# Transformer stack with two attention branches, expert routing and gated delta layer

A Trainium2 kernel in Tile, and a series of changes to it. Each change is traced through the code, then its result is given.

The kernel carries 256 tokens of width 1024 through two attention branches, a routed mixture of 32 experts, a gated delta-rule layer, a block attention layer and two feed-forward layers. Weights stream by `nc.sync.dma_start` through a ring of eight buffers; dense layers split operands into high and low `F32R` parts and sum three products in PSUM. The `psum` pool has the tags "mm", "sc" and "tp" with two slots each. In the delta-rule layer, `lockstep` advances two `chunks` generators in turn, one step up to each `yield`, so that the work of two head pairs interleaves in code order. The framework records each tile's reads and writes, places the semaphores from them, and frees a slot after its tile's last access.

## The inputs

The reference program's inputs, by name, type and shape:

~~~text
x: float32 [1, 256, 1024]
norm_mix_g: float32 [1024]
w_in: float32 [1024, 7424]
b_gate: float32 [2, 1024]
qn_a: float32 [3, 64]
kn_a: float32 [3, 64]
qn_b: float32 [64]
kn_b: float32 [64]
w_proj_a: float32 [512, 1024]
w_proj_b: float32 [512, 1024]
w_out: float32 [1024, 1024]
norm_ffn_g: float32 [1024]
w_router: float32 [1024, 32]
b_router: float32 [32]
w_gate_up: float32 [32, 1024, 2048]
b_gate_up: float32 [32, 2048]
w_down: float32 [32, 1024, 1024]
b_down: float32 [32, 1024]
a_w_in_2: float32 [1, 1024, 4112]
a_conv_2: float32 [1, 4, 3072]
a_a_log_2: float32 [1, 8]
a_dt_bias_2: float32 [1, 8]
a_norm_g_2: float32 [1, 128]
a_w_out_2: float32 [1, 1024, 1024]
b_w_qkv_2: float32 [1, 1024, 3072]
b_w_out_2: float32 [1, 1024, 1024]
c_w_in_2: float32 [0, 1024, 6144]
c_gn_g_2: float32 [0, 2048]
c_w_out_2: float32 [0, 2048, 1024]
f_w13_2: float32 [2, 1024, 5632]
f_w2_2: float32 [2, 2816, 1024]
ln1_g_2: float32 [2, 1024]
ln1_b_2: float32 [2, 1024]
ln2_g_2: float32 [2, 1024]
ln2_b_2: float32 [2, 1024]
~~~

## The kernel

This version passes the check below. Parts that the changes do not touch are left out, as marked.

~~~python
import math
from contextlib import ExitStack
import numpy as np
import concourse.bass as bass
import concourse.tile as tile
from concourse import mybir
from concourse.bass import ds
from concourse._compat import with_exitstack
F32 = mybir.dt.float32
F32R = mybir.dt.float32r
I32 = mybir.dt.int32
U32 = mybir.dt.uint32
AF = mybir.ActivationFunctionType
OP = mybir.AluOpType
AX = mybir.AxisListType
D = 1024
S = 256
NE = 32
NEG = -1e30
RING = 8
ALPHA = (2 * 2) ** 0.25
def bcast(ap, n):
    return bass.AP(tensor=ap.tensor, offset=ap.offset, ap=[[0, n]] + [list(x) for x in ap.ap])
class Ring:
    def __init__(self, nc, pool, plan, depth):
        self.nc, self.pool, self.plan, self.depth = nc, pool, plan, depth
        self.tiles, self.at, self.freed = [], 0, 0
    def _load(self):
        i = len(self.tiles)
        if i >= len(self.plan):
            return
        shape, parts = self.plan[i]
        t = self.pool.tile([128, 2048], F32, name="ring")
# ... lines 34 to 39 left out
        for dst, src in parts:
            self.nc.sync.dma_start(dst(v), src)
        self.tiles.append(v)
    def prime(self):
        while len(self.tiles) < min(self.depth, len(self.plan)):
            self._load()
    def get(self):
        v = self.tiles[self.at]
        self.tiles[self.at] = None if False else v
        self.at += 1
        return v
    def free(self):
        self.freed += 1
        self._load()
def lockstep(*gens):
    gens = list(gens)
    while gens:
        gens = [g for g in gens if next(g, 0) is None]
@with_exitstack
def kernel_body(ctx: ExitStack, tc: tile.TileContext, a, out):
    nc = tc.nc
    P = nc.NUM_PARTITIONS
    cst = ctx.enter_context(tc.tile_pool(name="cst", bufs=1))
    ringp = ctx.enter_context(tc.tile_pool(name="ringp", bufs=RING))
    split = ctx.enter_context(tc.tile_pool(name="split", bufs=3))
    psum = ctx.enter_context(tc.tile_pool(name="psum", bufs=2, space=bass.MemoryType.PSUM))
    plan = []
    same = lambda v: v
    def cols(w, k0, nk, c0, n):
        return w[k0 * 128:(k0 + nk) * 128, c0:c0 + n].rearrange("(k p) c -> p k c", p=128)
    w_in = a["w_in"]
    def plan_cols(w, c0, n=512, nk=8, per=4):
        for k in range(0, nk, per):
            plan.append(((per, n), [(same, cols(w, k, per, c0, n))]))
    plan_cols(w_in, 4608)
    plan_cols(w_in, 5120, 256, 8, 8)
    for hp in range(4):
        for g in range(3):
            for k in range(0, 8, 4):
                plan.append(((4, 384), [(same, cols(w_in, k, 4, (hp * 3 + g) * 384, 384))]))
    plan_cols(w_in, 5376)
    plan_cols(w_in, 5376 + 512)
# ... lines 82 to 90 left out
    for e in range(0, NE, 2):
        for f in (e, e + 1):
            for k in range(8):
                plan.append(((2048,), [(same, a["w_gate_up"][f, k * 128:(k + 1) * 128, :])]))
        for k in range(0, 8, 2):
            for f in (e, e + 1):
                plan.append(((2, 1024), [(same, cols(a["w_down"][f], k, 2, 0, 1024))]))
    Z0 = 3 * D
    ZG = ((Z0 + 672, 368), (Z0, 336), (Z0 + 336, 336))
# ... lines 100 to 107 left out
    def plan_ffn(i):
        w13, w2 = a["f_w13"][i], a["f_w2"][i]
        for j in range(11):
            plan_cols(w13, j * 256, 256, 8, 8)
            plan_cols(w13, 2816 + j * 256, 256, 8, 8)
        plan_cols(w2, 0, 1024, 22, 2)
# ... lines 114 to 121 left out
    def const(name, shape, src, eng=nc.scalar):
        t = cst.tile(shape, F32, name=name)
        eng.dma_start(t, src)
        return t
    b1 = ctx.enter_context(ExitStack())
    res = b1.enter_context(tc.tile_pool(name="res1", bufs=1))
    wk = b1.enter_context(tc.tile_pool(name="wk1", bufs=2))
    xp = wk.tile([128, 2, D], F32, name="big8", bufs=1)
# ... lines 130 to 133 left out
    maskA = res.tile([128, 2, 512], F32)
    nc.scalar.dma_start(maskA, a["c_mask_a"].rearrange("(t p) k -> p t k", p=128))
    rope_a = res.tile([128, 2, 3, 16], F32)
    nc.scalar.dma_start(rope_a[:, :, 0:2, :], a["c_rope_a"].rearrange("(t p) (c d) -> p t c d", p=128, c=2))
    rope_b = res.tile([128, 2, 2, 64], F32)
    nc.scalar.dma_start(rope_b, a["c_rope_b"].rearrange("(t p) (c d) -> p t c d", p=128, c=2))
    gqk_a = res.tile([128, 2, 3, 64], F32)
    nc.scalar.dma_start(gqk_a[:, 0], bcast(a["qn_a"], 128))
    nc.scalar.dma_start(gqk_a[:, 1], bcast(a["kn_a"], 128))
    gqk_b = res.tile([128, 2, 64], F32)
# ... lines 144 to 147 left out
    ones = cst.tile([128, 128], F32)
# ... lines 149 to 153 left out
    mhalf = cst.tile([128, 32], F32)
    nc.gpsimd.memset(mhalf, -0.5)
    def rsqrt(dst, src, scale, eps):
        n = dst.shape[-1]
        nc.gpsimd.tensor_scalar(dst, src, scale, eps, op0=OP.mult, op1=OP.add)
        nc.gpsimd.tensor_tensor(dst, dst, mhalf[:, :n], op=OP.pow)
    def f32(ap):
        return ap.bitcast(F32)
    class Halves:
        def __init__(self, n_tiles, unit, ahead=2):
            self.left, self.unit, self.ahead = n_tiles, unit, ahead
            self.q, self.cur, self.pos = [], None, 0
        def _emit(self):
# ... lines 167 to 174 left out
            wh = split.tile([128, 1024], F32R, name="wh")
            wl = split.tile([128, 1024], F32R, name="wl")
# ... lines 177 to 188 left out
            return True
        def get(self):
            while len(self.q) <= self.ahead and self._emit():
                pass
            return self.q.pop(0)
    def dense_tok(ps, xh, xl, hv, nk, n, unit, k0=0, first=True, last=True):
        for k in range(nk):
            if k % unit == 0:
                wh, wl = hv.get()
            for t in range(2):
                hs = xh[:, k0 + k, t * 128:(t + 1) * 128]
                ls = xl[:, k0 + k, t * 128:(t + 1) * 128]
                u = k % unit
                o = ps[:, t, :n]
                nc.tensor.matmul(o, hs, wh[:, u], start=first and k == 0, stop=False)
                nc.tensor.matmul(o, hs, wl[:, u], start=False, stop=False)
                nc.tensor.matmul(o, ls, wh[:, u], start=False, stop=last and k == nk - 1)
    def transposed(dst_fn, src, nd, evac):
        for k in range(0, nd, 2):
            pt = psum.tile([128, 2, 256], F32, name="tp")
            for kk in range(2):
                for t in range(2):
                    nc.tensor.transpose(pt[:, kk, t * 128:(t + 1) * 128],
                                        src[:, t, (k + kk) * 128:(k + kk + 1) * 128], ident)
            evac(k, pt)
    ss = wk.tile([128, 24], F32, name="ss")
    sq = wk.tile([128, 2, 512], F32, name="sq", bufs=1)
    hT_h = res.tile([128, 8, S], F32R)
    hT_l = res.tile([128, 8, S], F32R)
    rs = wk.tile([128, 24], F32, name="rs")
# ... lines 219 to 224 left out
    def evac_h(k, pt):
        for kk in range(2):
            nc.scalar.activation(hT_h[:, k + kk], pt[:, kk], AF.Copy, scale=g_mix[:, k + kk:k + kk + 1])
            nc.vector.scalar_tensor_tensor(hT_l[:, k + kk], pt[:, kk], g_mix[:, k + kk:k + kk + 1],
                                           f32(hT_h[:, k + kk]), op0=OP.mult, op1=OP.subtract)
    transposed(None, hx, 8, evac_h)
    def qk_a(ps, which, dstT):
        q = wk.tile([128, 2, 6, 64], F32, name="qn")
        gain = gqk_a[:, which, :, None, :].to_broadcast([128, 3, 2, 64])
        n = 384
        sqt = wk.tile([128, 2, 512], F32, name="sq", bufs=1)
        nc.scalar.activation(sqt[:, :, :n], ps[:, :, :n], AF.Square)
        s_ = wk.tile([128, 24], F32, name="ss")
        r_ = wk.tile([128, 24], F32, name="rs")
# ... lines 239 to 247 left out
        tmp = wk.tile([128, 2, 6, 16], F32, name="rtmp")
# ... lines 249 to 254 left out
        for g0, ng in ((0, 2), (2, 1)):
            pt = psum.tile([128, 2, 256], F32, name="tp")
# ... lines 257 to 261 left out
    def qk_b(ps, which, dstT, nh):
        q = wk.tile([128, 2, 8, 64], F32, name="tmp4")[:, :, :nh]
        n, nb = nh * 64, nh // 2
        sqt = wk.tile([128, 2, 512], F32, name="sq", bufs=1)
        nc.scalar.activation(sqt[:, :, :n], ps[:, :, :n], AF.Square)
        s_ = wk.tile([128, 24], F32, name="ss")
        r_ = wk.tile([128, 24], F32, name="rs")
# ... lines 269 to 277 left out
        tmp = wk.tile([128, 2, 8, 64], F32, name="tmp4")[:, :, :nh]
# ... lines 279 to 287 left out
        for b0 in range(0, nb, 2):
            pt = psum.tile([128, 2, 256], F32, name="tp")
# ... lines 290 to 295 left out
    oA_h = res.tile([128, 4, S], F32R)
    oA_l = res.tile([128, 4, S], F32R)
    oB_h = res.tile([128, 4, S], F32R)
    oB_l = res.tile([128, 4, S], F32R)
    QA, KA, VA = {}, {}, {}
    def att_a(hp):
        q, k, v = QA[hp], KA[hp], VA[hp]
        Pm, PT = {}, {}
        def scores(h, t):
            sc = psum.tile([128, 512], F32, name="sc")
# ... lines 306 to 311 left out
            pm = wk.tile([128, 512], F32, name="pm", bufs=4)
            mx = wk.tile([128, 4], F32, name="mx", bufs=4)
# ... lines 314 to 320 left out
        def flip(h):
            pt = wk.tile([128, 8, 128], F32, name="pt")
            for half in range(2):
                tp = psum.tile([128, 4, 128], F32, name="tp")
# ... lines 325 to 333 left out
        def pv(h, o):
            pt = PT[h]
            oo = o[64 * h:64 * h + 64]
            vs = lambda g, t: v[:, t, g, 64 * h:64 * h + 64]
            pq = pt.rearrange("p (b t) k -> p b (t k)", t=2)
            nc.tensor.matmul(oo, vs(0, 0), pq[:, 0], start=True, stop=False, skip_group_check=True)
            nc.tensor.matmul(oo, vs(0, 1), pq[:, 1], start=False, stop=False, skip_group_check=True)
            for g in (1, 2):
                for t in range(2):
                    nc.tensor.matmul(oo[:, t * 128:(t + 1) * 128], vs(g, t), pt[:, 2 + 2 * g + t],
                                     start=False, stop=(g == 2), skip_group_check=True)
# ... lines 345 to 350 left out
        o = psum.tile([128, 256], F32, name="sc")
# ... lines 352 to 355 left out
    def att_b(b):
        Pm, PT = {}, {}
        def scores(x):
            sc = psum.tile([128, 2, 256], F32, name="sc")
# ... lines 360 to 362 left out
            pm = wk.tile([128, 2, 256], F32, name="pm", bufs=4)
            mx = wk.tile([128, 8], F32, name="mxb", bufs=4)
# ... lines 365 to 373 left out
        def flip(x):
            tp = psum.tile([128, 2, 256], F32, name="tp")
            for kt in range(2):
                for t in range(2):
                    nc.tensor.transpose(tp[:, kt, t * 128:(t + 1) * 128], Pm[x][:, t, kt * 128:(kt + 1) * 128], ident)
            pt = wk.tile([128, 8, 128], F32, name="pt")[:, :4].rearrange("p (a b) c -> p a (b c)", a=2)
            nc.vector.tensor_copy(pt, tp)
            PT[x] = pt
# ... lines 382 to 385 left out
        o = psum.tile([128, 256], F32, name="sc")
# ... lines 387 to 392 left out
    qB = res.tile([128, 4, S], F32)
    kB = res.tile([128, 1, S], F32)
    vB = res.tile([128, 2, 128], F32)
    ps = psum.tile([128, 2, 512], F32, name="mm")
    dense_tok(ps, hT_h, hT_l, Halves(2, 2), 8, 512, 2)
    qk_b(ps, 0, qB, 8)
    ps = psum.tile([128, 2, 512], F32, name="mm")
# ... lines 400 to 403 left out
    for hp in range(4):
        QA[hp] = wk.tile([128, 3, S], F32, name="qa")
        KA[hp] = wk.tile([128, 3, S], F32, name="ka")
        VA[hp] = wk.tile([128, 2, 3, 128], F32, name="va")
        for g in range(3):
            ps = psum.tile([128, 2, 512], F32, name="mm")
# ... lines 410 to 416 left out
    gb = wk.tile([128, 2, D], F32, name="big8", bufs=1)
    nc.gpsimd.dma_start(gb.rearrange("p a b -> p (a b)"), bcast(a["b_gate"], 128))
    acc = cst.tile([128, 2, D], F32)
    merged = acc
    sig = {}
    def gates(br):
        hv = Halves(4, 2)
        for c in range(2):
            ps = psum.tile([128, 2, 512], F32, name="mm")
            dense_tok(ps, hT_h, hT_l, hv, 8, 512, 2)
            sig[c] = wk.tile([128, 2, 512], F32, name="tmp4")
            nc.vector.tensor_tensor(sig[c], ps, gb[:, br, None, c * 512:(c + 1) * 512].to_broadcast([128, 2, 512]),
                                    op=OP.add)
            nc.scalar.activation(sig[c], sig[c], AF.Sigmoid)
    def branch(br, oh, ol):
        hv = Halves(2, 2)
        for c in range(2):
            ps = psum.tile([128, 2, 512], F32, name="mm")
            dense_tok(ps, oh, ol, hv, 4, 512, 2)
            m = merged[:, :, c * 512:(c + 1) * 512]
            if br == 0:
                nc.vector.tensor_tensor(m, ps, sig[c], op=OP.mult)
            else:
                nc.vector.tensor_tensor(sig[c], ps, sig[c], op=OP.mult)
                nc.vector.tensor_tensor(m, m, sig[c], op=OP.add)
# ... lines 442 to 446 left out
    def evac_m(k, pt):
        for kk in range(2):
            nat = pt[:, kk].rearrange("p (r j i) -> p i j r", r=4, j=4)
            v = lambda t: t[:, k + kk].rearrange("p (i j r) -> p i j r", j=4, r=4)
            nc.scalar.activation(v(mT_h), nat, AF.Copy)
            nc.vector.tensor_tensor(v(mT_l), nat, v(f32(mT_h)), op=OP.subtract)
    transposed(None, merged, 8, evac_m)
    xn = wk.tile([128, 2, D], F32, name="big8", bufs=1)
    nc.scalar.dma_start(xn, a["x"].rearrange("(t p) d -> p t d", p=128))
    hv = Halves(4, 2)
    for c in range(2):
        ps = psum.tile([128, 2, 512], F32, name="mm")
        dense_tok(ps, mT_h, mT_l, hv, 8, 512, 2)
        s_ = slice(c * 512, (c + 1) * 512)
        nc.vector.tensor_tensor(acc[:, :, s_], ps, xn[:, :, s_], op=OP.add)
    b1.close()
    b2 = ctx.enter_context(ExitStack())
    mres = b2.enter_context(tc.tile_pool(name="mres", bufs=1))
    mp = b2.enter_context(tc.tile_pool(name="mp", bufs=2))
    g_ffn_row = mres.tile([128, D], F32)
    nc.gpsimd.dma_start(g_ffn_row, bcast(a["norm_ffn_row"], 128))
    bgu = mres.tile([128, NE * 16], F32)
    nc.gpsimd.dma_start(bgu, a["b_gate_up"])
    b_down = mres.tile([NE, D], F32)
    nc.gpsimd.dma_start(b_down, a["b_down"])
    x1T = mp.tile([128, 8, S], F32, name="big8", bufs=1)
    def evac_x1(k, pt):
        nc.scalar.activation(x1T[:, k:k + 2], pt, AF.Copy)
    transposed(None, acc, 8, evac_x1)
    lp = psum.tile([128, 2, NE], F32, name="sc")
    for t in range(2):
        for k in range(8):
            nc.tensor.matmul(lp[:, t], x1T[:, k, t * 128:(t + 1) * 128], wr[:, k], start=k == 0, stop=k == 7)
    ssm = mres.tile([128, 2], F32)
    rsm = mres.tile([128, 2], F32)
    sqm = mp.tile([128, 2, 512], F32, name="ysb")
    for t in range(2):
        nc.scalar.activation(sqm.rearrange("p a b -> p (a b)"), acc[:, t], AF.Square, accum_out=ssm[:, t:t + 1])
    rsqrt(rsm, ssm, 1.0 / D, 1e-6)
    lg = mres.tile([128, 2, NE], F32)
    mx8 = mres.tile([128, 2, 8], F32)
    ix8 = mres.tile([128, 2, 8], U32)
    ixf = mres.tile([128, 2, 8], F32)
# ... lines 490 to 494 left out
    oh = mres.tile([128, 2, 4, NE], F32)
    for t in range(2):
        nc.vector.tensor_tensor(oh[:, t], iota64[:, None, :NE].to_broadcast([128, 4, NE]),
                                ixf[:, t, :4, None].to_broadcast([128, 4, NE]), op=OP.is_equal)
    sel = mres.tile([128, 2, NE], F32)
    nc.vector.tensor_reduce(sel, oh.rearrange("p t j e -> p t e j"), axis=AX.X, op=OP.add)
    rkp = psum.tile([128, 3, NE], F32, name="sc")
# ... lines 502 to 506 left out
    rk = mres.tile([128, 2, NE], F32)
    nc.vector.scalar_tensor_tensor(rk, rkp[:, :2], 1.0, sel, op0=OP.add, op1=OP.mult)
    nc.vector.tensor_scalar(rk, rk, -1.0, None, op0=OP.add)
    cmax = mres.tile([128, 1], F32)
    cmaxi = mres.tile([128, 1], I32)
    nc.vector.tensor_reduce(cmax, rkp[:, 2], axis=AX.X, op=OP.max)
    nc.vector.tensor_copy(cmaxi, cmax)
    g4 = mres.tile([128, 2, 4], F32)
    gsum = mres.tile([128, 4], F32)
# ... lines 516 to 520 left out
    gm = mres.tile([128, 2, NE], F32)
# ... lines 522 to 524 left out
    h2 = mp.tile([128, 2, D], F32, name="big8", bufs=1)
    h2_h = mres.tile([128, 2, D], F32R)
    h2_l = mres.tile([128, 2, D], F32R)
# ... lines 528 to 531 left out
    gmT = mres.tile([NE, S], F32)
    tp = psum.tile([128, 2, 128], F32, name="tp")
# ... lines 534 to 536 left out
    for t in range(2):
        for n in range(2):
            o = psum.tile([128, 512], F32, name="tp")
# ... lines 540 to 542 left out
    def gather(rks, n, xe):
        ps = mp.tile([128, 2, n, 64], F32R, name="psel%d" % n)
# ... lines 545 to 548 left out
        for k in range(0, 8, 2):
            tp = psum.tile([128, 2, 256], F32, name="tp")
# ... lines 551 to 557 left out
    def gate_up(x, wt, bias):
        ps = psum.tile([128, 2, 512], F32, name="mm")
# ... lines 560 to 566 left out
        gu = mp.tile([128, 2, 512], F32, name="gu")
        act = mp.tile([128, 8, 64], F32, name="act", bufs=3)
        for n in range(2):
            nc.scalar.activation(gu[:, n], ps[:, n], AF.Copy)
            tp = psum.tile([128, 4, 128], F32, name="tp")
            for j in range(4):
                nc.tensor.transpose(tp[:, j], gu[:, n, j * 128:(j + 1) * 128], ident)
            g = mp.tile([128, 4, 64], F32, name="g")
            u = mp.tile([128, 4, 64], F32, name="u")
            sg = mp.tile([128, 4, 64], F32, name="sg")
# ... lines 577 to 585 left out
    def combine(y, rks, gms, rows):
        g = mp.tile([128, 2, 128], F32, name="gsel")
        for t in range(2):
            for h in range(rows // 64):
                nc.vector.tensor_scalar(g[:, t, 64 * h:64 * h + 64], iota64, rks(t, h), gms(t, h),
                                        op0=OP.is_equal, op1=OP.mult)
        tp = psum.tile([128, 2, 128], F32, name="tp")
        for t in range(2):
            nc.tensor.transpose(tp[:rows, t], g[:, t, :rows], ident)
        gT = mp.tile([128, 2, 128], F32, name="gT")
        nc.vector.tensor_copy(gT[:rows], tp[:rows])
        for t in range(2):
            for n in range(2):
                o = psum.tile([128, 512], F32, name="sc")
                nc.tensor.matmul(o, gT[:rows, t], y[:rows, n], start=True, stop=True)
                s_ = acc[:, t, n * 512:(n + 1) * 512]
                nc.vector.tensor_tensor(s_, s_, o, op=OP.add)
    most = nc.values_load(cmaxi[0:1, 0:1], skip_runtime_bounds_check_because="only compared")
    with tc.If(most > 64):
        with tc.For_i(0, NE, 1) as e:
            rke = mp.tile([128, 2, 1], F32, name="rke", bufs=1)
            gme = mp.tile([128, 2, 1], F32, name="gme", bufs=1)
            be = mp.tile([128, 16], F32, name="be", bufs=1)
# ... lines 609 to 611 left out
            for w in range(1, 4):
                rkw = mp.tile([128, 2, 1], F32, name="rkw")
                nc.vector.tensor_scalar(rkw, rke, -64.0 * w, None, op0=OP.add)
                xe = mp.tile([128, 8, 64], F32, name="xe1", bufs=1)
                gather(lambda t: rkw[:, t], 1, xe)
                def wt(k):
                    if k is None:
                        return None
                    w_ = mp.tile([128, 2048], F32, name="big8", bufs=1)
                    nc.sync.dma_start(w_, a["w_gate_up"][ds(e, 1), k * 128:(k + 1) * 128, :]
                                      .rearrange("a p f -> p (a f)"))
                    return w_
                act = gate_up(lambda k: xe[:, k], wt, be)
                ps = psum.tile([128, 2, 512], F32, name="mm")
                for k in range(8):
                    w_ = mp.tile([128, 2048], F32, name="big8", bufs=1)
                    nc.sync.dma_start(w_[:, :D], a["w_down"][ds(e, 1), k * 128:(k + 1) * 128, :]
                                      .rearrange("a p f -> p (a f)"))
                    for n in range(2):
                        nc.tensor.matmul(ps[:64, n], act[:, k], w_[:, n * 512:(n + 1) * 512],
                                         start=k == 0, stop=k == 7, skip_group_check=True)
                y = mp.tile([128, 2, 512], F32, name="ysb")
                nc.scalar.activation(y[:64], ps[:64], AF.Copy)
                combine(y, lambda t, h: rkw[:, t], lambda t, h: gme[:, t], 64)
    def free_ring(k):
        if k is None:
            ring.free()
            return None
        return ring.get()
    for e in range(0, NE, 2):
        if e % 4 == 0:
            xe = mp.tile([128, 8, 256], F32, name="xe")
            gather(lambda t: rk[:, t, e:e + 4], 4, xe)
        acts = []
        for f in (e, e + 1):
            o = (f % 4) * 64
            acts.append(gate_up(lambda k: xe[:, k, o:o + 64], free_ring, bgu[:, f * 16:(f + 1) * 16]))
        ps = psum.tile([128, 2, 512], F32, name="mm")
        for k in range(0, 8, 2):
            w2 = [ring.get(), ring.get()]
            for kk in range(2):
                for n in range(2):
# ... lines 654 to 659 left out
        y = mp.tile([128, 2, 512], F32, name="ysb")
        nc.scalar.activation(y, ps, AF.Copy)
        combine(y, lambda t, h: rk[:, t, e + h:e + h + 1], lambda t, h: gm[:, t, e + h:e + h + 1], 128)
    b2.close()
    r2 = ctx.enter_context(tc.tile_pool(name="r2", bufs=1))
    xT_h = r2.tile([128, 8, S], F32R)
    xT_l = r2.tile([128, 8, S], F32R)
    res_t = acc
    lncol = r2.tile([128, 4, 2, 8], F32)
    nc.gpsimd.dma_start(lncol, a["c_ln_cols"].rearrange("p (l c k) -> p l c k", l=4, c=2))
    def evac_plain(k, pt):
        nc.scalar.activation(xT_h[:, k:k + 2], pt, AF.Copy)
        nc.vector.tensor_tensor(xT_l[:, k:k + 2], pt, f32(xT_h[:, k:k + 2]), op=OP.subtract)
    transposed(None, res_t, 8, evac_plain)
    def dense_feat(ps, hv, nf, unit, k):
        wh, wl = hv.get()
        for u in range(unit):
            for f in range(nf):
                c = slice(f * 128, (f + 1) * 128)
                o = ps[:, f]
                first = k + u == 0 and f % 2 == 0
                nc.tensor.matmul(o, wh[:, u, c], xT_h[:, k + u], start=first, stop=False, skip_group_check=True)
                nc.tensor.matmul(o, wl[:, u, c], xT_h[:, k + u], start=False, stop=False, skip_group_check=True)
                nc.tensor.matmul(o, wh[:, u, c], xT_l[:, k + u], start=False, stop=k + u == 7, skip_group_check=True)
    def layer_norm(ln, pool, want_T=True):
        x = res_t
        gb = pool.tile([128, 2048], F32, name="lnrow", bufs=1)
        nc.gpsimd.dma_start(gb, bcast(a["c_ln_rows"][ln], 128))
        gb = gb.rearrange("p (a b) -> p a b", a=2)
        st = pool.tile([128, 2, 2, 6], F32, name="bnst")
        mv = pool.tile([128, 2, 2], F32, name="bnmv")
        rstd = pool.tile([128, 2], F32, name="lnrs")
        for t in range(2):
            for n in range(2):
                nc.vector.bn_stats(st[:, t, n], x[:, t, n * 512:(n + 1) * 512])
            nc.vector.bn_aggr(mv[:, t], st[:, t].rearrange("p a b -> p (a b)"))
        rsqrt(rstd, mv[:, :, 1], 1.0, 1e-5)
        for t in range(2):
            nc.vector.tensor_scalar(x[:, t], x[:, t], mv[:, t, 0:1], rstd[:, t:t + 1], op0=OP.subtract, op1=OP.mult)
        if want_T:
            def evac(k, pt):
                for kk in range(2):
                    gc_, bc_ = lncol[:, ln, 0, k + kk:k + kk + 1], lncol[:, ln, 1, k + kk:k + kk + 1]
                    full = pool.tile([128, S], F32, name="lnfull")
                    nc.scalar.activation(xT_h[:, k + kk], pt[:, kk], AF.Identity, scale=gc_, bias=bc_)
                    nc.vector.tensor_scalar(full, pt[:, kk], gc_, bc_, op0=OP.mult, op1=OP.add)
                    nc.vector.tensor_tensor(xT_l[:, k + kk], full, f32(xT_h[:, k + kk]), op=OP.subtract)
# ... lines 707 to 710 left out
    def out_proj(oh, ol):
        hv = Halves(4, 2)
        for c in range(2):
            ps = psum.tile([128, 2, 512], F32, name="mm")
            dense_tok(ps, oh, ol, hv, 8, 512, 2)
            s_ = slice(c * 512, (c + 1) * 512)
            nc.vector.scalar_tensor_tensor(res_t[:, :, s_], res_t[:, :, s_], ALPHA, ps, op0=OP.mult, op1=OP.add)
    def ffn(i, ln, last):
        with tc.tile_pool(name="ff1_%d" % i, bufs=1) as fr, tc.tile_pool(name="ff2_%d" % i, bufs=2) as fw:
            aT_h = fr.tile([128, 22, S], F32R)
            aT_l = fr.tile([128, 22, S], F32R)
            hv = Halves(22, 4)
            for j in range(11):
                ps = psum.tile([128, 2, 2, 256], F32, name="mm")
                for x in range(2):
                    for k in (0, 4):
                        dense_feat(ps[:, x], hv, 2, 4, k)
                s_ = fw.tile([128, 2, 256], F32, name="silu")
                nc.scalar.activation(s_, ps[:, 0], AF.Silu)
                nc.vector.tensor_tensor(s_, ps[:, 1], s_, op=OP.mult)
                nc.scalar.activation(aT_h[:, 2 * j:2 * j + 2], s_, AF.Copy)
                nc.vector.tensor_tensor(aT_l[:, 2 * j:2 * j + 2], s_, f32(aT_h[:, 2 * j:2 * j + 2]), op=OP.subtract)
            hv = Halves(11, 1)
            pss = [psum.tile([128, 2, 512], F32, name="mm") for _ in range(2)]
            for k in range(22):
                wh, wl = hv.get()
                for n in range(2):
                    c = slice(n * 512, (n + 1) * 512)
                    for t in range(2):
                        hs = aT_h[:, k, t * 128:(t + 1) * 128]
                        ls = aT_l[:, k, t * 128:(t + 1) * 128]
                        o = pss[n][:, t]
                        nc.tensor.matmul(o, hs, wh[:, 0, c], start=k == 0, stop=False)
                        nc.tensor.matmul(o, hs, wl[:, 0, c], start=False, stop=False)
                        nc.tensor.matmul(o, ls, wh[:, 0, c], start=False, stop=k == 21)
            for n in range(2):
                s_ = slice(n * 512, (n + 1) * 512)
                nc.vector.scalar_tensor_tensor(res_t[:, :, s_], res_t[:, :, s_], ALPHA, pss[n], op0=OP.mult, op1=OP.add)
            layer_norm(ln, fw, want_T=not last)
    def gdn():
        with tc.tile_pool(name="gd1", bufs=1) as gr, tc.tile_pool(name="gd2", bufs=2) as gw:
            conv = gr.tile([128, 8, 3, 4], F32)
            nc.gpsimd.dma_start(conv, a["a_conv"].rearrange("p (h f j) -> p h f j", h=8, f=3))
            dtb = gr.tile([128, 8], F32)
            nc.gpsimd.dma_start(dtb, bcast(a["a_dt_bias"], 128))
            alog = gr.tile([128, 8], F32)
            nc.gpsimd.dma_start(alog, bcast(a["a_a_log"], 128))
            ng = gr.tile([128, 1], F32)
            nc.gpsimd.dma_start(ng, a["a_norm_g"])
            cmask = gr.tile([128, 128], F32)
            nc.gpsimd.dma_start(cmask, a["c_causal"])
            upper = gr.tile([128, 128], F32)
            nc.gpsimd.dma_start(upper, a["c_upper"])
            lev = gr.tile([128, 7, 128], F32)
            nc.gpsimd.dma_start(lev, a["c_levels"].rearrange("p (l c) -> p l c", l=7))
            O = gr.tile([128, 2, D], F32)
            ba = gr.tile([128, 2, 16], F32)
            def zproj(groups, ba=None):
                hv = Halves(2 * len(groups), 2)
                for i, (c0, n) in enumerate(groups):
                    ps = psum.tile([128, 2, 512], F32, name="mm")
                    dense_tok(ps, xT_h, xT_l, hv, 8, n, 2)
                    nz = min(n, Z0 + D - c0)
                    if ba is not None:
                        nc.vector.tensor_copy(ba, ps[:, :, nz:n])
                    z = gr.tile([128, 2, 352], F32, name="z%d" % (0 if ba is not None else 1))[:, :, :nz]
                    nc.scalar.activation(z, ps[:, :, :nz], AF.Silu)
                    yield c0 - Z0, z
            z0 = next(zproj(ZG[:1], ba))
            sm = lambda nm: gr.tile([128, 2, 8], F32, name=nm)
            beta, x_, ax, e_, u_, d_, i0, g_ = [sm("gs%d" % i) for i in range(8)]
            bl, al = ba[:, :, 0:8], ba[:, :, 8:16]
            V = nc.vector
# ... lines 784 to 801 left out
            gp = psum.tile([128, 3, 8], F32, name="sc")
# ... lines 803 to 805 left out
            gc_ = gr.tile([128, 3, 8], F32)
            V.tensor_copy(gc_, gp)
            eg1 = gr.tile([128, 8], F32)
            kd0 = gr.tile([128, 8], F32)
# ... lines 810 to 812 left out
            dT = gr.tile([128, 8, 2, 128], F32)
            egR = gr.tile([128, 8, 128], F32)
            for t in range(2):
                for h0 in (0, 4):
                    rp = psum.tile([128, 4, 128], F32, name="sc")
                    for h in range(4):
                        nc.tensor.matmul(rp[:, h], g_[:, t, h0 + h:h0 + h + 1].to_broadcast([128, 128]), upper,
                                         start=True, stop=True)
                    for h in range(4):
# ... lines 822 to 827 left out
            cs = [slice(0, 128), slice(128, 256)]
            T4 = [(hh, t) for hh in range(2) for t in range(2)]
            def project(p):
                qkv = gw.tile([128, 2048], F32, name="big")[:, :1536].rearrange("p (a b c) -> p a b c", a=2, b=3)
                for hh in range(2):
                    h = 2 * p + hh
                    ps = psum.tile([128, 4, 256], F32, name="mm")
                    for k in range(0, 8, 2):
                        dense_feat(ps, hv, 3, 2, k)
                    for f in range(3):
                        w_ = lambda j: conv[:, h, f, j:j + 1]
                        nc.scalar.activation(qkv[:, hh, f], ps[:, f], AF.Copy, scale=w_(3))
                        for sft in range(1, 4):
                            V.scalar_tensor_tensor(qkv[:, hh, f, sft:], ps[:, f, :S - sft], w_(3 - sft),
                                                   qkv[:, hh, f, sft:], op0=OP.mult, op1=OP.add)
                    nc.scalar.activation(qkv[:, hh], qkv[:, hh], AF.Silu)
                return qkv
            def chunks(p, qkv):
                hs = slice(2 * p, 2 * p + 2)
                ssq = gw.tile([128, 2, 2, 2], F32, name="ssq%d" % (p % 2), bufs=1)
                rr = gw.tile([128, 2, 2, 2], F32, name="rr%d" % (p % 2), bufs=1)
                flat = lambda x: x.rearrange("p a b c -> p (a b c)")
                kf = gw.tile([128, 2, 2, 128], F32, name="kf%d" % (p % 2), bufs=1)
                for hh in range(2):
                    yield
                    tq = psum.tile([128, 2, 2, 128], F32, name="tp")
                    for i in range(2):
                        for t in range(2):
                            nc.tensor.transpose(tq[:, i, t], qkv[:, hh, i, cs[t]], ident)
                    for i in range(2):
                        for t in range(2):
                            sq_ = gw.tile([128, 128], F32, name="gsq")
                            nc.scalar.activation(sq_, tq[:, i, t], AF.Square, accum_out=ssq[:, hh, i, t:t + 1])
                    nc.scalar.activation(kf[:, hh], tq[:, 1], AF.Copy)
                rsqrt(flat(rr), flat(ssq), 1.0, 1e-6)
                rq, rk_ = rr[:, :, 0], rr[:, :, 1]
                cb = gw.tile([128, 2, 2], F32, name="cb%d" % (p % 2), bufs=1)
                ck = gw.tile([128, 2, 2], F32, name="ck%d" % (p % 2), bufs=1)
                cq = gw.tile([128, 2, 2, 2], F32, name="cq%d" % (p % 2), bufs=1)
                V.tensor_tensor(cb, rk_, beta[:, :, hs].rearrange("p t h -> p h t"), op=OP.mult)
                V.tensor_tensor(ck[:, :, 0], rk_[:, :, 0], kd0[:, hs], op=OP.mult)
                V.scalar_tensor_tensor(ck[:, :, 1], cb[:, :, 1], -1.0, eg1[:, hs], op0=OP.mult, op1=OP.mult)
                V.tensor_scalar(cq[:, 0], rq, 128.0 ** -0.5, None, op0=OP.mult)
                V.tensor_tensor(cq[:, 1], cq[:, 0], cq[:, 0], op=OP.mult)
                vb = gw.tile([128, 2, 2, 128], F32, name="vb%d" % (p % 2), bufs=1)
                V.tensor_tensor(kf, kf, ck[:, :, :, None].to_broadcast([128, 2, 2, 128]), op=OP.mult)
                yield
                tpv = psum.tile([128, 2, 2, 128], F32, name="tp")
                for hh, t in T4:
                    nc.tensor.transpose(tpv[:, hh, t], qkv[:, hh, 2, cs[t]], ident)
                V.tensor_tensor(vb, tpv, beta[:, :, hs].rearrange("p t h -> p h t")[:, :, :, None]
                                .to_broadcast([128, 2, 2, 128]), op=OP.mult)
                yield
                rp = psum.tile([128, 2, 2, 128], F32, name="sc")
                for hh, t in T4:
                    nc.tensor.matmul(rp[:, hh, t], cb[:, hh, t:t + 1].to_broadcast([128, 128]), ident,
                                     start=True, stop=True)
                dTp = dT[:, hs]
                t1 = gw.tile([128, 2, 2, 128], F32, name="BT%d" % (p % 2), bufs=1)
                V.tensor_tensor(t1, rp, dTp, op=OP.mult)
                LT = gw.tile([128, 2, 2, 128], F32, name="LT%d" % (p % 2), bufs=1)
                AT = gw.tile([128, 2, 2, 128], F32, name="AT%d" % (p % 2), bufs=1)
                for i, dst in ((1, LT), (0, AT)):
                    yield
                    kk_ = psum.tile([128, 2, 2, 128], F32, name="sc")
                    for hh, t in T4:
                        nc.tensor.matmul(kk_[:, hh, t], qkv[:, hh, 1, cs[t]], qkv[:, hh, i, cs[t]],
                                         start=True, stop=True)
                    for hh, t in T4:
                        V.scalar_tensor_tensor(dst[:, hh, t], kk_[:, hh, t], rr[:, hh, 1, t:t + 1],
                                               (t1 if i else dTp)[:, hh, t], op0=OP.mult, op1=OP.mult)
                W = gw.tile([128, 4, 128], F32, name="W%d" % (p % 2), bufs=1)
                L4 = LT.rearrange("p a b c -> p (a b) c")
                lv = lambda l: lev[:, l, None, :].to_broadcast([128, 4, 128])
                V.tensor_tensor(W, L4, lv(0), op=OP.mult)
                V.tensor_tensor(W, ident[:, None, :].to_broadcast([128, 4, 128]), W, op=OP.subtract)
                for l in range(1, 7):
                    yield
                    tx = psum.tile([128, 4, 128], F32, name="tp")
                    for i in range(4):
                        nc.tensor.transpose(tx[:, i], W[:, i], ident)
                    X = gw.tile([128, 4, 128], F32, name="X%d" % (p % 2), bufs=1)
                    nc.scalar.activation(X, tx, AF.Copy)
                    yield
                    pb = psum.tile([128, 4, 128], F32, name="sc")
                    for i in range(4):
                        nc.tensor.matmul(pb[:, i], L4[:, i], X[:, i], start=True, stop=True)
                    BT = gw.tile([128, 4, 128], F32, name="BT%d" % (p % 2), bufs=1)
                    V.tensor_tensor(BT, pb, lv(l), op=OP.mult)
                    yield
                    pz = psum.tile([128, 4, 128], F32, name="sc")
                    for i in range(4):
                        nc.tensor.matmul(pz[:, i], BT[:, i], W[:, i], start=True, stop=True)
                    V.tensor_tensor(W, W, pz, op=OP.subtract)
                qd = gw.tile([128, 2, 128], F32, name="qd%d" % (p % 2), bufs=1)
                V.tensor_tensor(qd, qkv[:, :, 0, 128:], egR[:, hs], op=OP.mult)
                yield
                pw = psum.tile([128, 4, 128], F32, name="sc")
                uw = gw.tile([128, 4, 128], F32, name="X%d" % (p % 2), bufs=1)
                for hh in range(2):
                    nc.tensor.matmul(pw[:, hh], W[:, 2 * hh], vb[:, hh, 0], start=True, stop=True)
                for hh in range(2):
                    nc.tensor.matmul(pw[:, 2 + hh], kf[:, hh, 1], W[:, 2 * hh + 1], start=True, stop=True)
                nc.scalar.activation(uw, pw, AF.Copy)
                yield
                p1 = psum.tile([128, 4, 128], F32, name="sc")
                sv = gw.tile([128, 4, 128], F32, name="BT%d" % (p % 2), bufs=1)
                for hh in range(2):
                    nc.tensor.matmul(p1[:, hh], kf[:, hh, 0], uw[:, hh], start=True, stop=True)
                V.tensor_copy(sv[:, :2], p1[:, :2])
                for hh in range(2):
# ... lines 939 to 941 left out
                yield
                po = psum.tile([128, 2, 2, 128], F32, name="sc")
# ... lines 944 to 947 left out
                sso = gw.tile([128, 2, 2], F32, name="sso%d" % (p % 2), bufs=1)
                ro = gw.tile([128, 2, 2], F32, name="ro%d" % (p % 2), bufs=1)
                for hh, t in T4:
                    sq_ = gw.tile([128, 128], F32, name="gsq")
                    nc.scalar.activation(sq_, po[:, hh, t], AF.Square, accum_out=sso[:, hh, t:t + 1])
                V.tensor_tensor(sso, sso, cq[:, 1], op=OP.mult)
                rsqrt(ro.rearrange("p a b -> p (a b)"), sso.rearrange("p a b -> p (a b)"), 1.0 / 128, 1e-6)
                V.tensor_tensor(ro, ro, cq[:, 0], op=OP.mult)
                for hh, t in T4:
                    h = 2 * p + hh
                    nc.scalar.activation(O[:, t, h * 128:(h + 1) * 128], po[:, hh, t], AF.Copy,
                                         scale=ro[:, hh, t:t + 1])
            pj = [project(0), project(1)]
            lockstep(chunks(0, pj[0]), chunks(1, pj[1]))
# ... lines 962 to 967 left out
            oT_h = gw.tile([128, 8, S], F32R, name="big")
            oT_l = gw.tile([128, 8, S], F32R, name="big")
            for h in range(8):
                to = psum.tile([128, 2, 128], F32, name="tp")
                for t in range(2):
                    nc.tensor.transpose(to[:, t], O[:, t, h * 128:(h + 1) * 128], ident)
                tof = to.rearrange("p a b -> p (a b)")
                nc.scalar.activation(oT_h[:, h], tof, AF.Copy, scale=ng)
                V.scalar_tensor_tensor(oT_l[:, h], tof, ng, f32(oT_h[:, h]), op0=OP.mult, op1=OP.subtract)
            out_proj(oT_h, oT_l)
            layer_norm(0, gw)
    def moba():
        with tc.tile_pool(name="mo1", bufs=1) as gr, tc.tile_pool(name="mo2", bufs=2) as gw:
            rope = gr.tile([128, 2, 2, 32], F32)
            nc.gpsimd.dma_start(rope, a["c_rope_m"].rearrange("(t p) (c d) -> p t c d", p=128, c=2))
            cmask = gr.tile([128, 256], F32)
            nc.gpsimd.memset(cmask[:, :128], 0.0)
            nc.gpsimd.dma_start(cmask[:, 128:], a["c_causal_q"])
            oT_h = gr.tile([128, 8, S], F32R)
            oT_l = gr.tile([128, 8, S], F32R)
            sc_ = 128.0 ** -0.5
            V = nc.vector
            hv = Halves(12, 2)
            for half in range(2):
                T = {}
                for i in range(2):
                    ps = psum.tile([128, 2, 512], F32, name="mm")
                    dense_tok(ps, xT_h, xT_l, hv, 8, 512, 2)
                    q = gw.tile([128, 2, 4, 128], F32, name="q")
                    nc.scalar.activation(q.rearrange("p t h d -> p t (h d)"), ps, AF.Copy)
                    tmp = gw.tile([128, 2, 4, 32], F32, name="rt")
# ... lines 999 to 1003 left out
                    T[i] = gw.tile([128, 4, S], F32, name="qT%d" % i)
                    for h in range(0, 4, 2):
                        tp = psum.tile([128, 2, 256], F32, name="tp")
# ... lines 1007 to 1010 left out
                ps = psum.tile([128, 2, 512], F32, name="mm")
                dense_tok(ps, xT_h, xT_l, hv, 8, 512, 2)
                v = gw.tile([128, 2, 4, 128], F32, name="v")
                nc.scalar.activation(v.rearrange("p t h d -> p t (h d)"), ps, AF.Copy)
                for h in range(4):
                    sp = psum.tile([128, 2, 256], F32, name="sc")
                    pm = gw.tile([128, 2, 256], F32, name="pm", bufs=3)
                    mx = gw.tile([128, 8], F32, name="mx", bufs=3)
# ... lines 1019 to 1025 left out
                    for t in range(2):
                        n = 128 * (t + 1)
                        nc.scalar.activation(pm[:, t, :n], pm[:, t, :n], AF.Exp, bias=mx[:, 2 + t:3 + t], scale=sc_,
                                             accum_out=mx[:, 4 + t:5 + t])
                    V.reciprocal(mx[:, 6:8], mx[:, 4:6])
# ... lines 1031 to 1033 left out
                    tp = psum.tile([128, 3, 128], F32, name="tp")
# ... lines 1035 to 1037 left out
                    pt = gw.tile([128, 3, 128], F32, name="pt", bufs=3)
                    V.tensor_copy(pt, tp)
                    o = psum.tile([128, 256], F32, name="sc")
# ... lines 1041 to 1043 left out
                    hh = half * 4 + h
                    nc.scalar.activation(oT_h[:, hh], o, AF.Copy)
                    V.tensor_tensor(oT_l[:, hh], o, f32(oT_h[:, hh]), op=OP.subtract)
            out_proj(oT_h, oT_l)
            layer_norm(2, gw)
    outs = {"gdn": gdn, "ffn0": lambda: ffn(0, 1, False), "moba": moba, "ffn1": lambda: ffn(1, 3, True)}
    for nm, f in outs.items():
        f()
    nc.sync.dma_start(out.rearrange("(t p) d -> p t d", p=128), res_t)
def host_layouts(inputs):
    f = np.float32
    A = {k: np.asarray(v) for k, v in inputs.items()}
# ... lines 1056 to 1090 left out
    def angles(pos, half, theta):
        inv = f(theta) ** (-(np.arange(half, dtype=f) / f(half)))
        ang = pos.astype(f)[:, None] * inv[None, :].astype(f)
        return np.cos(ang).astype(f), np.sin(ang).astype(f)
# ... lines 1095 to 1124 left out
_OUT = (S, D)
def kernel(**inputs):
# ... lines 1127 to 1131 left out
    for name, arr in host_layouts(inputs).items():
        arrays[f"in_{name}_dram"] = arr
        aps[name] = nc.dram_tensor(f"in_{name}_dram", arr.shape, mybir.dt.from_np(arr.dtype),
                                   kind="ExternalInput").ap()
    out = nc.dram_tensor("out_0_dram", _OUT, F32, kind="ExternalOutput").ap()
# ... lines 1137 to 1141 left out
~~~

## The check

Each version is built for the chip and then run in the instruction-level simulator with its race detector on. The run must end, and the outputs must be finite and agree with the reference within bounds. A version can fail by a data race (a PSUM bank conflict among them), a semaphore race, a deadlock, NaN or inf, wrong values, a read of memory that it has not written, or a refusal by the build. The simulator fills memory that was never written with NaN and refuses most reads of bytes that still belong to an earlier tile. Tile gives a tile its slot at its first write; tiles of one tag take their slots in the order in which the code first writes them, while other ready work may be reordered; a deadlock over slots is found when the kernel is built.

## Change 1, to the kernel above

~~~diff
--- before.py
+++ after.py
@@ -939,14 +939,13 @@
                     nc.tensor.matmul(p1[:, 2 + hh], W[:, 2 * hh + 1], vb[:, hh, 1], start=True, stop=False)
                     nc.tensor.matmul(p1[:, 2 + hh], uw[:, 2 + hh], sv[:, hh], start=False, stop=True)
                 V.tensor_copy(sv[:, 2:], p1[:, 2:])
-                yield
                 po = psum.tile([128, 2, 2, 128], F32, name="sc")
                 for hh in range(2):
                     nc.tensor.matmul(po[:, hh, 0], AT[:, hh, 0], uw[:, hh], start=True, stop=True)
                     nc.tensor.matmul(po[:, hh, 1], qd[:, hh], sv[:, hh], start=True, stop=False)
                     nc.tensor.matmul(po[:, hh, 1], AT[:, hh, 1], sv[:, 2 + hh], start=False, stop=True)
-                sso = gw.tile([128, 2, 2], F32, name="sso%d" % (p % 2), bufs=1)
-                ro = gw.tile([128, 2, 2], F32, name="ro%d" % (p % 2), bufs=1)
+                sso = gw.tile([128, 2, 2], F32, name="sso")
+                ro = gw.tile([128, 2, 2], F32, name="ro")
                 for hh, t in T4:
                     sq_ = gw.tile([128, 128], F32, name="gsq")
                     nc.scalar.activation(sq_, po[:, hh, t], AF.Square, accum_out=sso[:, hh, t:t + 1])
~~~

The change drops the `yield` between the `p1` and `po` stages of `chunks` and allocates `sso` and `ro` under tags common to both parities with the pool's two buffers. Two things are to be checked: whether the two slots of `sso` and `ro` cover every such tile live across lockstepped generators, and whether the "sc" slots free in the order in which `p1` and `po` are now first written.

`sso` is first written by four `AF.Square` activations through `accum_out`, scaled by `cq[:, 1]`, and last read by `rsqrt`, which fills `ro`. `ro` is last read as `scale=ro[:, hh, t:t + 1]`. No `yield` lies between the allocation of `sso` and the generator's end, so `lockstep` writes all of pair 0's uses before pair 1's first. One tile of each tag is in use at a time in code order, against two slots; a third waits only on reads already ahead of it.

The "sc" tiles are now first written as `pw`(0), `pw`(1), `p1`(0), `po`(0), `p1`(1), `po`(1). `p1`(0) and `po`(0) need the two `pw` slots, both emptied by `nc.scalar.activation(uw, pw, AF.Copy)` a step earlier. `p1`(1) needs the slot of `p1`(0), last read by `V.tensor_copy(sv[:, 2:], p1[:, 2:])`. `po`(1) can take that of `po`(0), last read by the `O` activations. Every release stands ahead of the write that needs it. The `po` matmuls that read `sv` still depend on the copies into it, so the values hold.

Verdict: it passes the check.

Result: the version passed the check.

## Change 2, to the kernel above

~~~diff
--- before.py
+++ after.py
@@ -56,8 +56,10 @@
     while gens:
         gens = [g for g in gens if next(g, 0) is None]
 @with_exitstack
-def kernel_body(ctx: ExitStack, tc: tile.TileContext, a, out):
+def kernel_body(ctx: ExitStack, tc: tile.TileContext, a, out, dbg=None):
     nc = tc.nc
+    dbg = dbg or {}
+    stop = dbg.get("stop")
     P = nc.NUM_PARTITIONS
     cst = ctx.enter_context(tc.tile_pool(name="cst", bufs=1))
     ringp = ctx.enter_context(tc.tile_pool(name="ringp", bufs=RING))
@@ -459,6 +461,9 @@
         dense_tok(ps, mT_h, mT_l, hv, 8, 512, 2)
         s_ = slice(c * 512, (c + 1) * 512)
         nc.vector.tensor_tensor(acc[:, :, s_], ps, xn[:, :, s_], op=OP.add)
+    if stop == "x1":
+        nc.sync.dma_start(out.rearrange("(t p) d -> p t d", p=128), acc)
+        return
     b1.close()
     b2 = ctx.enter_context(ExitStack())
     mres = b2.enter_context(tc.tile_pool(name="mres", bufs=1))
@@ -660,6 +665,9 @@
         y = mp.tile([128, 2, 512], F32, name="ysb")
         nc.scalar.activation(y, ps, AF.Copy)
         combine(y, lambda t, h: rk[:, t, e + h:e + h + 1], lambda t, h: gm[:, t, e + h:e + h + 1], 128)
+    if stop == "o1":
+        nc.sync.dma_start(out.rearrange("(t p) d -> p t d", p=128), acc)
+        return
     b2.close()
     r2 = ctx.enter_context(tc.tile_pool(name="r2", bufs=1))
     xT_h = r2.tile([128, 8, S], F32R)
@@ -858,8 +866,7 @@
                         for t in range(2):
                             sq_ = gw.tile([128, 128], F32, name="gsq")
                             nc.scalar.activation(sq_, tq[:, i, t], AF.Square, accum_out=ssq[:, hh, i, t:t + 1])
-                    nc.scalar.activation(kf[:, hh], tq[:, 1], AF.Copy)
-                rsqrt(flat(rr), flat(ssq), 1.0, 1e-6)
+                    rsqrt(rr[:, hh].rearrange("p a b -> p (a b)"), ssq[:, hh].rearrange("p a b -> p (a b)"), 1.0, 1e-6)
                 rq, rk_ = rr[:, :, 0], rr[:, :, 1]
                 cb = gw.tile([128, 2, 2], F32, name="cb%d" % (p % 2), bufs=1)
                 ck = gw.tile([128, 2, 2], F32, name="ck%d" % (p % 2), bufs=1)
@@ -1049,6 +1056,8 @@
     outs = {"gdn": gdn, "ffn0": lambda: ffn(0, 1, False), "moba": moba, "ffn1": lambda: ffn(1, 3, True)}
     for nm, f in outs.items():
         f()
+        if stop == nm:
+            break
     nc.sync.dma_start(out.rearrange("(t p) d -> p t d", p=128), res_t)
 def host_layouts(inputs):
     f = np.float32
~~~

The change adds a `dbg` argument with early stops, removes the activation copying `tq[:, 1]` into `kf[:, hh]`, and runs `rsqrt` once per `hh`. Two things are to be checked: whether each `rsqrt` on `rr[:, hh]` follows all writes of `ssq[:, hh]`, and whether every element of `kf` is written before `V.tensor_tensor(kf, kf, ...)` reads it.

In each `hh` pass, four `AF.Square` activations write `ssq[:, hh, i, t:t + 1]` for `i` and `t` in 0 and 1. The new `rsqrt` stands behind those inner loops, and its flattened views hold exactly these four columns, so `mhalf[:, :n]` takes 4 of 32. The recorded dependence puts each call after its four sums, and two calls fill all eight columns of `rr`. The `dbg` code is idle: the untouched call cannot pass a parameter that did not exist, so `stop` is `None` and every comparison is false.

`kf` has 2 × 2 × 128 = 512 elements per partition. The deleted activation was what put `tq[:, 1]` there. Between the allocation and `V.tensor_tensor(kf, kf, ck[:, :, :, None]...)` no line now writes it. That multiply is both the first write, which gives the tile its slot, and a read of all 512 elements.

The generator for `p` = 0 reaches it first, with tag "kf0". Its bytes are either never written or left by a tile of a closed pool, and the check refuses both.

Verdict: it reads memory that it has not written, or goes out of bounds.

Result: the version read memory that it had not written, or went out of bounds.

~~~text
RuntimeError: Attempt to read data for sbuf tensor kf0_8077 (id: 1294) accessed memory that's potentially conflicting with
  - u_7329 (line 580, id: 1193)
  - g_7344 (line 579, id: 1195)
~~~

## Change 3, to the kernel above

This one passes the check and is taken as given; a later change starts from it.

~~~diff
--- before.py
+++ after.py
@@ -56,8 +56,10 @@
     while gens:
         gens = [g for g in gens if next(g, 0) is None]
 @with_exitstack
-def kernel_body(ctx: ExitStack, tc: tile.TileContext, a, out):
+def kernel_body(ctx: ExitStack, tc: tile.TileContext, a, out, dbg=None):
     nc = tc.nc
+    dbg = dbg or {}
+    stop = dbg.get("stop")
     P = nc.NUM_PARTITIONS
     cst = ctx.enter_context(tc.tile_pool(name="cst", bufs=1))
     ringp = ctx.enter_context(tc.tile_pool(name="ringp", bufs=RING))
@@ -459,6 +461,9 @@
         dense_tok(ps, mT_h, mT_l, hv, 8, 512, 2)
         s_ = slice(c * 512, (c + 1) * 512)
         nc.vector.tensor_tensor(acc[:, :, s_], ps, xn[:, :, s_], op=OP.add)
+    if stop == "x1":
+        nc.sync.dma_start(out.rearrange("(t p) d -> p t d", p=128), acc)
+        return
     b1.close()
     b2 = ctx.enter_context(ExitStack())
     mres = b2.enter_context(tc.tile_pool(name="mres", bufs=1))
@@ -660,6 +665,9 @@
         y = mp.tile([128, 2, 512], F32, name="ysb")
         nc.scalar.activation(y, ps, AF.Copy)
         combine(y, lambda t, h: rk[:, t, e + h:e + h + 1], lambda t, h: gm[:, t, e + h:e + h + 1], 128)
+    if stop == "o1":
+        nc.sync.dma_start(out.rearrange("(t p) d -> p t d", p=128), acc)
+        return
     b2.close()
     r2 = ctx.enter_context(tc.tile_pool(name="r2", bufs=1))
     xT_h = r2.tile([128, 8, S], F32R)
@@ -1049,6 +1057,8 @@
     outs = {"gdn": gdn, "ffn0": lambda: ffn(0, 1, False), "moba": moba, "ffn1": lambda: ffn(1, 3, True)}
     for nm, f in outs.items():
         f()
+        if stop == nm:
+            break
     nc.sync.dma_start(out.rearrange("(t p) d -> p t d", p=128), res_t)
 def host_layouts(inputs):
     f = np.float32
~~~

## Change 4, on top of change 3

~~~diff
--- before.py
+++ after.py
@@ -855,10 +855,11 @@
                 ssq = gw.tile([128, 2, 2, 2], F32, name="ssq%d" % (p % 2), bufs=1)
                 rr = gw.tile([128, 2, 2, 2], F32, name="rr%d" % (p % 2), bufs=1)
                 flat = lambda x: x.rearrange("p a b c -> p (a b c)")
-                kf = gw.tile([128, 2, 2, 128], F32, name="kf%d" % (p % 2), bufs=1)
+                tpq = []
                 for hh in range(2):
                     yield
                     tq = psum.tile([128, 2, 2, 128], F32, name="tp")
+                    tpq.append(tq)
                     for i in range(2):
                         for t in range(2):
                             nc.tensor.transpose(tq[:, i, t], qkv[:, hh, i, cs[t]], ident)
@@ -866,8 +867,7 @@
                         for t in range(2):
                             sq_ = gw.tile([128, 128], F32, name="gsq")
                             nc.scalar.activation(sq_, tq[:, i, t], AF.Square, accum_out=ssq[:, hh, i, t:t + 1])
-                    nc.scalar.activation(kf[:, hh], tq[:, 1], AF.Copy)
-                rsqrt(flat(rr), flat(ssq), 1.0, 1e-6)
+                    rsqrt(rr[:, hh].rearrange("p a b -> p (a b)"), ssq[:, hh].rearrange("p a b -> p (a b)"), 1.0, 1e-6)
                 rq, rk_ = rr[:, :, 0], rr[:, :, 1]
                 cb = gw.tile([128, 2, 2], F32, name="cb%d" % (p % 2), bufs=1)
                 ck = gw.tile([128, 2, 2], F32, name="ck%d" % (p % 2), bufs=1)
@@ -877,8 +877,10 @@
                 V.scalar_tensor_tensor(ck[:, :, 1], cb[:, :, 1], -1.0, eg1[:, hs], op0=OP.mult, op1=OP.mult)
                 V.tensor_scalar(cq[:, 0], rq, 128.0 ** -0.5, None, op0=OP.mult)
                 V.tensor_tensor(cq[:, 1], cq[:, 0], cq[:, 0], op=OP.mult)
+                kf = gw.tile([128, 2, 2, 128], F32, name="kf%d" % (p % 2), bufs=1)
                 vb = gw.tile([128, 2, 2, 128], F32, name="vb%d" % (p % 2), bufs=1)
-                V.tensor_tensor(kf, kf, ck[:, :, :, None].to_broadcast([128, 2, 2, 128]), op=OP.mult)
+                for hh, t in T4:
+                    nc.scalar.activation(kf[:, hh, t], tpq[hh][:, 1, t], AF.Copy, scale=ck[:, hh, t:t + 1])
                 yield
                 tpv = psum.tile([128, 2, 2, 128], F32, name="tp")
                 for hh, t in T4:
~~~

The change keeps both `tq` tiles in `tpq`, runs `rsqrt` per `hh`, and writes `kf` by activations that scale `tpq[hh][:, 1, t]` by `ck`. Two things are to be checked: whether each activation reads a finished `ck[:, hh, t:t + 1]` matching its slice of `kf`, and whether the two "tp" slots suffice for the `tq` tiles both lockstepped `chunks` generators hold until `kf` is written.

`ck[:, :, 0]` comes from `rk_[:, :, 0]` and `kd0`, `ck[:, :, 1]` from `cb[:, :, 1]` and `eg1`. Both are indexed by `hh` and `t`, as are `kf[:, hh, t]` and `tpq[hh][:, 1, t]`, and the recorded dependence makes each activation wait for `ck`. The values match. Each of these two writes spans both `hh`, however, so `ck` needs `rr[:, 1]` and thereby the squares of the second `tq`.

"tp" has two slots, and `lockstep` alternates the generators. In the first round both stop at the `yield` before `tq`. In the second, generator 0 writes its `hh` = 0 tile into one slot and generator 1 writes its own into the other. Neither is freed, because the `kf` activations have still to read `[:, 1, t]`.

In the third round generator 0's `hh` = 1 transposes need a third slot. Freeing its first tile needs `kf`, which needs `ck`, then `rr[:, 1]`, then `ssq[:, 1]`, then these very transposes. Generator 1's tile is held by the same chain, with its own second `tq` queued behind. Three tiles must live at once in two slots, so the circle never opens.

Verdict: it deadlocks.

Result: the version deadlocked.

~~~text
DeadlockException: Deadlock detected!
Tile tp_8109 (needed by I-8110, InstMatmult from kernel.py::865) is waiting for a slot of tag 'tp' (without tag= or offset=, a tile's tag is its name) of pool 'psum' (bufs=2); all of that tag's slots are held by tp_8079, tp_8094.
Tile big_8567 (needed by I-8661, InstActivation from kernel.py::847) is waiting for a slot of tag 'big' (without tag= or offset=, a tile's tag is its name) of pool 'gd2' (bufs=2); all of that tag's slots are held by big_7639, big_7862.
Tile mm_8781 (needed by I-8786, InstMatmult from kernel.py::689) is waiting for a slot of tag 'mm' (without tag= or offset=, a tile's tag is its name) of pool 'psum' (bufs=2); all of that tag's slots are held by mm_8568, mm_8674.
[cut]
~~~

## Change 5, to the kernel above

~~~diff
--- before.py
+++ after.py
@@ -896,13 +896,12 @@
                     for hh, t in T4:
                         V.scalar_tensor_tensor(dst[:, hh, t], kk_[:, hh, t], rr[:, hh, 1, t:t + 1],
                                                (t1 if i else dTp)[:, hh, t], op0=OP.mult, op1=OP.mult)
-                W = gw.tile([128, 4, 128], F32, name="W%d" % (p % 2), bufs=1)
+                W = gw.tile([128, 4, 128], F32, name="W")
                 L4 = LT.rearrange("p a b c -> p (a b) c")
                 lv = lambda l: lev[:, l, None, :].to_broadcast([128, 4, 128])
                 V.tensor_tensor(W, L4, lv(0), op=OP.mult)
                 V.tensor_tensor(W, ident[:, None, :].to_broadcast([128, 4, 128]), W, op=OP.subtract)
                 for l in range(1, 7):
-                    yield
                     tx = psum.tile([128, 4, 128], F32, name="tp")
                     for i in range(4):
                         nc.tensor.transpose(tx[:, i], W[:, i], ident)
~~~

The change allocates `W` under one tag with the pool's two buffers instead of one per parity, and drops the `yield` opening each pass of the `l` loop. Two things are to be checked: whether two "W" slots hold each lockstepped generator's `W` through its last read, and whether each `tx` gets a "tp" slot and transposes `W` after its latest subtraction.

Each `chunks` call makes one `W`, and as a local tile it is read only within that call. `lockstep(chunks(0, pj[0]), chunks(1, pj[1]))` drains both generators before it returns, which is two tiles for two slots. Eight heads at two per `p` leave `p` = 2 and 3, two more tiles, first written behind every read of the first two in code order. Each waits only on instructions ahead of it. A `W` takes 4 × 128 × 4 = 2048 bytes per partition, so two slots use the space of "W0" and "W1".

Each `tx` receives four transposes and is emptied by `nc.scalar.activation(X, tx, AF.Copy)` before the next `yield`. `tq` and `tpv` are likewise last read before the `yield` that follows them. The next "tp" tile's first write thus always stands behind the previous one's last read, and two slots suffice. Within a generator the order is unchanged: `tx` follows `V.tensor_tensor(W, W, pz, op=OP.subtract)`, or for `l` = 1 the subtraction from `ident`. The transposes read what that instruction wrote, a recorded dependence that the framework guards by semaphore.

Verdict: it passes the check.

Result: the version passed the check.
